# A change to a kernel

A Trainium2 kernel in Tile. Each change is traced through the code before it is run; then its result is given, and at the end why.

## The reference

~~~python
import jax, jax.numpy as jnp
from jax import lax
import numpy as np
D_MODEL = 1024
BATCH = 1
SEQ = 512
DEPTH = 1
N_ATTN_HEADS = 8
HEAD_DIM = 64
ATTN_WIDTH = N_ATTN_HEADS * HEAD_DIM
POOL_WIDTH = D_MODEL - ATTN_WIDTH
POOL_WINDOWS = (2, 4, 8, 16)
N_POOL_GROUPS = len(POOL_WINDOWS)
POOL_GROUP = POOL_WIDTH // N_POOL_GROUPS
IN_WIDTH = 3 * ATTN_WIDTH + POOL_WIDTH
MOBA_BLOCK = 256
MOBA_TOPK = 3
QUERY_CHUNK = 32
D_FF = 4 * D_MODEL
EPS = 1e-6
kernel_name = "hymba_moba_pool_sqrelu_block"
def _alibi_slopes(n_heads):
    return jnp.asarray(2.0 ** (-8.0 * np.arange(1, n_heads + 1) / n_heads), dtype=jnp.float32)
def rms_norm(x, g):
    xf = x.astype(jnp.float32)
    y = xf * lax.rsqrt(jnp.mean(xf * xf, axis=-1, keepdims=True) + EPS)
    return (y * g.astype(jnp.float32)).astype(x.dtype)
def moba_attention(q, k, v):
    B, H, S, Dh = q.shape
    nb = -(-S // MOBA_BLOCK)
    pad = nb * MOBA_BLOCK - S
    kp = jnp.pad(k, ((0, 0), (0, 0), (0, pad), (0, 0)))
    vp = jnp.pad(v, ((0, 0), (0, 0), (0, pad), (0, 0)))
    kb = kp.reshape(B, H, nb, MOBA_BLOCK, Dh)
    vb = vp.reshape(B, H, nb, MOBA_BLOCK, Dh)
    slopes = _alibi_slopes(H)
    scale = HEAD_DIM ** -0.5
    counts = jnp.asarray(np.clip(S - np.arange(nb) * MOBA_BLOCK, 1, MOBA_BLOCK), dtype=jnp.float32)
    kmean = kb.astype(jnp.float32).sum(axis=3) / counts[:, None]
    pos = jnp.arange(S)
    qblk = pos // MOBA_BLOCK
    gate = jnp.einsum('bhtd,bhnd->bhtn', q.astype(jnp.float32), kmean)
    past = jnp.arange(nb)[None, :] < qblk[:, None]
    gate = jnp.where(past[None, None], gate, -jnp.inf)
    n_sel = max(1, min(MOBA_TOPK, nb - 1))
    _, sel = lax.top_k(gate, n_sel)
    sel_valid = jnp.arange(n_sel)[None, :] < qblk[:, None]
    nc = S // QUERY_CHUNK
    qc = q.reshape(B, H, nc, QUERY_CHUNK, Dh).transpose(2, 0, 1, 3, 4)
    selc = sel.reshape(B, H, nc, QUERY_CHUNK, n_sel).transpose(2, 0, 1, 3, 4)
    validc = sel_valid.reshape(nc, QUERY_CHUNK, n_sel)
    bi = jnp.arange(B)[:, None, None, None]
    hi = jnp.arange(H)[None, :, None, None]
    blk_off = jnp.arange(MOBA_BLOCK)
    def chunk(args):
        c, q_c, sel_c, valid_c = args
        t = c * QUERY_CHUNK + jnp.arange(QUERY_CHUNK)
        own = t[0] // MOBA_BLOCK
        k_own = lax.dynamic_index_in_dim(kb, own, axis=2, keepdims=False)
        v_own = lax.dynamic_index_in_dim(vb, own, axis=2, keepdims=False)
        s_own = own * MOBA_BLOCK + blk_off
        sc_own = jnp.einsum('bhtd,bhsd->bhts', q_c, k_own).astype(jnp.float32) * scale
        dist_own = (t[:, None] - s_own[None, :]).astype(jnp.float32)
        sc_own = sc_own - slopes[:, None, None] * dist_own[None]
        sc_own = jnp.where((s_own[None, :] <= t[:, None])[None, None], sc_own, -jnp.inf)
        k_sel = kb[bi, hi, sel_c]
        v_sel = vb[bi, hi, sel_c]
        s_sel = sel_c[..., None] * MOBA_BLOCK + blk_off
        sc_sel = jnp.einsum('bhtd,bhtrsd->bhtrs', q_c, k_sel).astype(jnp.float32) * scale
        dist_sel = (t[None, None, :, None, None] - s_sel).astype(jnp.float32)
        sc_sel = sc_sel - slopes[None, :, None, None, None] * dist_sel
        sc_sel = jnp.where(valid_c[None, None, :, :, None], sc_sel, -jnp.inf)
        scores = jnp.concatenate(
            [sc_own, sc_sel.reshape(B, H, QUERY_CHUNK, n_sel * MOBA_BLOCK)], axis=-1)
        p = jax.nn.softmax(scores, axis=-1)
        p_own = p[..., :MOBA_BLOCK].astype(v.dtype)
        p_sel = p[..., MOBA_BLOCK:].reshape(B, H, QUERY_CHUNK, n_sel, MOBA_BLOCK).astype(v.dtype)
        out = (jnp.einsum('bhts,bhsd->bhtd', p_own, v_own)
               + jnp.einsum('bhtrs,bhtrsd->bhtd', p_sel, v_sel))
        return out.astype(q.dtype)
    out = lax.map(chunk, (jnp.arange(nc), qc, selc, validc))
    return out.transpose(1, 2, 0, 3, 4).reshape(B, H, S, Dh)
def multiscale_pool(u, w_pool, pool_scale):
    B, S, _ = u.shape
    ug = u.astype(jnp.float32).reshape(B, S, N_POOL_GROUPS, POOL_GROUP)
    cs = jnp.cumsum(ug, axis=1)
    pos = jnp.arange(S)
    outs = []
    for g, w in enumerate(POOL_WINDOWS):
        c = cs[:, :, g]
        prev = jnp.pad(c, ((0, 0), (w, 0), (0, 0)))[:, :S]
        cnt = jnp.minimum(pos + 1, w).astype(jnp.float32)[None, :, None]
        outs.append((c - prev) / cnt - ug[:, :, g])
    mixed = jnp.stack(outs, axis=2)
    y = jnp.einsum('bsgc,gcd->bsgd', mixed, w_pool.astype(jnp.float32))
    y = y.reshape(B, S, POOL_WIDTH) * pool_scale.astype(jnp.float32)
    return y.astype(u.dtype)
def setup_inputs(seed: int = 0) -> dict:
    key = jax.random.key(seed)
    ks = jax.random.split(key, 12)
    f32 = jnp.float32
    x = jax.random.normal(ks[0], (BATCH, SEQ, D_MODEL), f32)
    norm_mix = 1.0 + 0.02 * jax.random.normal(ks[1], (DEPTH, D_MODEL), f32)
    w_in = jax.random.normal(ks[2], (DEPTH, D_MODEL, IN_WIDTH), f32) * D_MODEL ** -0.5
    w_pool = jax.random.normal(ks[3], (DEPTH, N_POOL_GROUPS, POOL_GROUP, POOL_GROUP), f32) * POOL_GROUP ** -0.5
    pool_scale = 1.0 + 0.02 * jax.random.normal(ks[4], (DEPTH, POOL_WIDTH), f32)
    w_out = jax.random.normal(ks[5], (DEPTH, D_MODEL, D_MODEL), f32) * D_MODEL ** -0.5
    norm_mlp = 1.0 + 0.02 * jax.random.normal(ks[6], (DEPTH, D_MODEL), f32)
    w_up = jax.random.normal(ks[7], (DEPTH, D_MODEL, D_FF), f32) * D_MODEL ** -0.5
    w_down = jax.random.normal(ks[8], (DEPTH, D_FF, D_MODEL), f32) * D_FF ** -0.5
    norm_final = 1.0 + 0.02 * jax.random.normal(ks[9], (D_MODEL,), f32)
    return {"x": x, "norm_mix": norm_mix, "w_in": w_in, "w_pool": w_pool,
            "pool_scale": pool_scale, "w_out": w_out, "norm_mlp": norm_mlp,
            "w_up": w_up, "w_down": w_down, "norm_final": norm_final}
def reference(x, norm_mix, w_in, w_pool, pool_scale, w_out, norm_mlp, w_up, w_down, norm_final):
    B, S, _ = x.shape
    for l in range(DEPTH):
        h = rms_norm(x, norm_mix[l])
        proj = h @ w_in[l]
        q, k, v, u = jnp.split(proj, [ATTN_WIDTH, 2 * ATTN_WIDTH, 3 * ATTN_WIDTH], axis=-1)
        to_heads = lambda t: t.reshape(B, S, N_ATTN_HEADS, HEAD_DIM).transpose(0, 2, 1, 3)
        a = moba_attention(to_heads(q), to_heads(k), to_heads(v))
        a = a.transpose(0, 2, 1, 3).reshape(B, S, ATTN_WIDTH)
        p = multiscale_pool(u, w_pool[l], pool_scale[l])
        x = x + jnp.concatenate([a, p], axis=-1) @ w_out[l]
        h = rms_norm(x, norm_mlp[l])
        x = x + jnp.square(jax.nn.relu(h @ w_up[l])) @ w_down[l]
    return rms_norm(x, norm_final)
_drawn_inputs = setup_inputs
def setup_inputs(seed=0):
    import zlib
    import numpy as np
    out = dict(_drawn_inputs(seed))
    spreads = {}
    factors = {'norm_mix': 4.136, 'pool_scale': 13.818, 'norm_mlp': 10.974, 'norm_final': 8.157}
    for name, (base, spread) in spreads.items():
        noise = np.random.default_rng([zlib.crc32(name.encode()), seed]).standard_normal(out[name].shape)
        drawn = base * np.exp(spread * noise) if base else spread * noise
        out[name] = __import__('jax').numpy.asarray(drawn.astype(out[name].dtype))
    for name, factor in factors.items():
        out[name] = (out[name] * factor).astype(out[name].dtype)
    return out
~~~

## The kernel

This version passes the check below.

~~~python
from contextlib import ExitStack
import concourse.bass as bass
import concourse.tile as tile
from concourse import mybir
from concourse.masks import make_identity
from concourse._compat import with_exitstack
F32 = mybir.dt.float32
F32R = mybir.dt.float32r
AF = mybir.ActivationFunctionType
ALU = mybir.AluOpType
PSUM = bass.MemoryType.PSUM
P = 128
D = 1024
T = 512
NT = T // P
KD = D // P
DFF = 4096
NF = DFF // P
NH = 8
HD = 64
AW = NH * HD
NPAIR = NH // 2
WINDOWS = (2, 4, 8, 16)
PAD = 16
EPS = 1e-6
BIG = 3.0e38
LAST = 4
LAST_AT = (8, 10, 11, 13)
HALVED = 3
WARM = 11
RAW = 3
PAIRS = 14
def in_program_order(tc):
    last = {}
    for i in tc.nc.cur_bb.bb.instructions:
        if i.engine in last:
            tc.add_manual_dep(i, last[i.engine].name,
                              mybir.DependencyInfo(mybir.DependencyClass.NoSync, mybir.DependencyReason.DATA),
                              reason="program order")
        last[i.engine] = i
@with_exitstack
def hybrid_block(
    ctx: ExitStack,
    tc: tile.TileContext,
    x: bass.AP,
    norm_mix: bass.AP,
    w_in: bass.AP,
    w_pool: bass.AP,
    pool_scale: bass.AP,
    w_out: bass.AP,
    norm_mlp: bass.AP,
    w_up: bass.AP,
    w_down: bass.AP,
    norm_final: bass.AP,
    out: bass.AP,
):
    nc = tc.nc
    def as32(t):
        return t.bitcast(F32)
    def tok(t):
        return slice(t * P, (t + 1) * P)
    HALF = (slice(0, 512), slice(512, 1024))
    const = ctx.enter_context(tc.tile_pool(name="const", bufs=1))
    small = ctx.enter_context(tc.tile_pool(name="small", bufs=2))
    wp = ctx.enter_context(tc.tile_pool(name="wp", bufs=4))
    xp = ctx.enter_context(tc.tile_pool(name="xp", bufs=1))
    hp = ctx.enter_context(tc.tile_pool(name="hp", bufs=2))
    ps = ctx.enter_context(tc.tile_pool(name="ps", bufs=8, space=PSUM))
    def bank():
        return ps.tile([P, 512], F32, tag="bank", name="bank")
    w_in_v = w_in[0].rearrange("(kd p) f -> p kd f", p=P)
    w_up_v = w_up[0].rearrange("(kd p) f -> p kd f", p=P)
    def cols_of(view, c):
        return view[:, :, c:c + P], [KD, P]
    def rows_of(w, c):
        return w[0, c * P:(c + 1) * P, :], [D]
    PCH = (7, 6, 5, 4)
    chunks = [cols_of(w_in_v, 0), cols_of(w_in_v, AW), cols_of(w_in_v, 3 * AW + 3 * P)]
    for i in range(1, NPAIR):
        chunks += [cols_of(w_in_v, c) for c in (i * P, 3 * AW + (3 - i) * P, AW + i * P)]
    chunks += [rows_of(w_out, c) for c in PCH + (0, 1, 2, 3)]
    chunks += [cols_of(w_up_v, f * P) for f in range(NF)]
    scr = ctx.enter_context(tc.tile_pool(name="scr", bufs=1, space=bass.MemoryType.DRAM))
    t2_t1l = [scr.tile([P, D], F32, tag=f"ta{p}", name=f"ta{p}") for p in range(PAIRS)]
    t3_t1h = [scr.tile([P, D], F32, tag=f"tb{p}", name=f"tb{p}") for p in range(PAIRS)]
    steps = [(0, p, k) for p in range(PAIRS) for k in range(2)]
    for p in range(PAIRS):
        steps.append((1, p, 1))
        if p in LAST_AT:
            steps.append((2, LAST_AT.index(p), 0))
    LEFT, RIGHT = HALF
    def rows(f, cols=slice(None)):
        return w_down[0, f * P:(f + 1) * P, cols]
    for sweep, p, k in steps:
        if sweep == 2:
            parts = [(slice(None), rows(2 * PAIRS + p))]
        elif sweep == 0:
            parts = [(LEFT, rows(2 * p + k, LEFT)), (RIGHT, (t2_t1l, t3_t1h)[k][p][:, LEFT])]
        else:
            parts = [(slice(None), rows(2 * p + 1))]
        chunks.append((parts, [D]))
    raws, more = [], []
    def load():
        if chunks:
            src, shape = chunks.pop(0)
            if more and len(more) % (RAW + 1) == 0:
                raw = more[0].tile([P] + shape, F32, tag="raw", name="raw")
            else:
                raw = wp.tile([P] + shape, F32, tag="raw", name="raw", bufs=RAW)
            if more:
                more.append(None)
            for cols, part in src if isinstance(src, list) else [(slice(None), src)]:
                nc.sync.dma_start(raw[:, cols], part)
            raws.append((raw, shape))
    def split_into(hi, lo, src, sub=None):
        nc.scalar.copy(hi, src)
        (sub or nc.vector).tensor_sub(lo, src, as32(hi))
    def next_split(hi=None, lo=None, sub=None):
        raw, shape = raws.pop(0)
        if hi is None:
            hi = wp.tile([P] + shape, F32R, tag="whi", name="whi")
            lo = wp.tile([P] + shape, F32R, tag="wlo", name="wlo")
        split_into(hi, lo, raw, sub)
        load()
        return hi, lo
    ready = []
    def prefetch(n, sub=None):
        for _ in range(n):
            ready.append(next_split(sub=sub))
    x_t = [xp.tile([P, D], F32, tag=f"x{t}", name=f"x{t}") for t in range(NT)]
    for cols in HALF:
        nc.sync.dma_start(x_t[0][:, cols], x[0, tok(0), cols])
    def bcast_row(src):
        t = const.tile([P, D], F32, tag="grow", name="grow")
        nc.sync.dma_start(t, bass.AP(tensor=src.tensor, offset=src.offset, ap=[[0, P], [1, D]]))
        return t
    g_row = const.tile([1, D], F32, tag="grow", name="g_row")
    nc.scalar.dma_start(g_row, norm_mix)
    ident = const.tile([P, P], F32, name="ident")
    make_identity(nc, ident)
    mhalf = const.tile([P, 1], F32, name="mhalf")
    nc.vector.memset(mhalf, -0.5)
    ones = const.tile([1, P], F32, name="ones")
    nc.vector.memset(ones, 1.0)
    nc.scalar.activation(small.tile([P, 1], F32, tag="ms", name="warm"), mhalf, AF.Square)
    warm = bank()
    for _ in range(WARM):
        nc.tensor.transpose(warm[:, :P], ident, ident)
    g_mix = [bank() for _ in HALF]
    for k, cols in enumerate(HALF):
        nc.tensor.matmul(g_mix[k], lhsT=ones, rhs=g_row[:, cols], start=True, stop=True)
    def mm3(acc, a, b, first, last):
        nc.tensor.matmul(acc, lhsT=a[0], rhs=b[0], start=first, stop=False)
        nc.tensor.matmul(acc, lhsT=a[0], rhs=b[1], start=False, stop=False)
        nc.tensor.matmul(acc, lhsT=a[1], rhs=b[0], start=False, stop=last)
    def squares(src, dump, ss, k):
        nc.scalar.activation(dump, src, AF.Square, scale=1.0 / 32, accum_out=ss[:, k:k + 1])
    def mean_of(ss):
        ms = small.tile([P, 1], F32, tag="ms", name="ms")
        nc.vector.scalar_tensor_tensor(ms, ss[:, 0:1], EPS, ss[:, 1:2], op0=ALU.add, op1=ALU.add)
        return ms
    def rsqrt(ms):
        rstd = small.tile([P, 1], F32, tag="rstd", name="rstd")
        nc.gpsimd.tensor_tensor(rstd, ms, mhalf, op=ALU.pow)
        return rstd
    def turn_half(src):
        tp = bank()
        for j in range(4):
            nc.tensor.transpose(tp[:, tok(j)], src[:, tok(j)], ident)
        return tp
    def blocks(tp):
        return tp.rearrange("p (j c) -> p j c", c=P)
    mix = ExitStack()
    cp = mix.enter_context(tc.tile_pool(name="cp", bufs=1, reuse_waits="tile"))
    cat_h = [cp.tile([P, T], F32R, tag=f"ch{c}", name=f"ch{c}") for c in range(KD)]
    cat_l = [cp.tile([P, T], F32R, tag=f"cl{c}", name=f"cl{c}") for c in range(KD)]
    v_s = cp.tile([P, NT, NPAIR, 4, HD], F32R, name="v_s")
    def v_split(t, acc):
        split_into(v_s[:, t, :, 0:4:3, :], v_s[:, t, :, 1:3, :], acc.rearrange("p (i j d) -> p i j d", j=2, d=HD))
    h_h = [hp.tile([P, KD // 2, T], F32R, tag="hh", name="hh") for _ in range(2)]
    h_l = [hp.tile([P, KD // 2, T], F32R, tag="hl", name="hl") for _ in range(2)]
    def hT(kd, sl=slice(None)):
        return h_h[kd // 4][:, kd % 4, sl], h_l[kd // 4][:, kd % 4, sl]
    with tc.tile_pool(name="s1", bufs=1, reuse_waits="tile") as s1:
        wv_raw = []
        def wv_load():
            j = len(wv_raw)
            wv_raw.append(s1.tile([P, 2, AW], F32, tag=f"wvr{j}", name=f"wvr{j}"))
            nc.sync.dma_start(wv_raw[j], w_in_v[:, 2 * j:2 * j + 2, 2 * AW:3 * AW])
        wv_load()
        wv_load()
        nc.sync.dma_start(x_t[1], x[0, tok(1), :])
        wv_load()
        wv_load()
        for t in (2, 3):
            nc.sync.dma_start(x_t[t], x[0, tok(t), :])
        for _ in range(RAW):
            load()
        wv_h = [s1.tile([P, AW], F32R, tag=f"wvh{kd}", name=f"wvh{kd}") for kd in range(KD)]
        wv_l = [s1.tile([P, AW], F32R, tag=f"wvl{kd}", name=f"wvl{kd}") for kd in range(KD)]
        def wv_hi(copy, *kds):
            for kd in kds:
                copy(wv_h[kd], wv_raw[kd // 2][:, kd % 2, :])
        def wv_lo(eng, *kds):
            for kd in kds:
                eng.tensor_sub(wv_l[kd], wv_raw[kd // 2][:, kd % 2, :], as32(wv_h[kd]))
        def stats(t):
            xn = s1.tile([P, D], F32, tag="xn", name="xn", bufs=2)
            ss = small.tile([P, 3], F32, tag="ss", name="ss")
            for k, cols in enumerate(HALF):
                squares(x_t[t][:, cols], xn[:, cols], ss, k)
            return xn, rsqrt(mean_of(ss))
        def normed(t, xn, rstd, halves=(0, 1)):
            for k in halves:
                nc.vector.scalar_tensor_tensor(xn[:, HALF[k]], x_t[t][:, HALF[k]], rstd, g_mix[k], op0=ALU.mult,
                                               op1=ALU.mult)
        def turned_hi(t, tps, halves=(0, 1)):
            for k in halves:
                nc.scalar.copy(h_h[k][:, :, tok(t)], blocks(tps[k]))
        def turned_lo(t, tps, halves=(0, 1)):
            for k in halves:
                nc.vector.tensor_sub(h_l[k][:, :, tok(t)], blocks(tps[k]), as32(h_h[k][:, :, tok(t)]))
        def values(t, acc, kds, order=("hh", "lh", "hl")):
            for n, pq in enumerate(order):
                for kd in kds:
                    a = hT(kd, tok(t))["hl".index(pq[0])]
                    w = (wv_h, wv_l)["hl".index(pq[1])][kd]
                    nc.tensor.matmul(acc, lhsT=a, rhs=w, start=n == 0 and kd == 0, stop=n == 2 and kd == KD - 1)
        xn, rstd = stats(0)
        normed(0, xn, rstd, (0,))
        wv_hi(nc.vector.tensor_copy, 0, 1)
        normed(0, xn, rstd, (1,))
        tps = [turn_half(xn[:, cols]) for cols in HALF]
        wv_hi(nc.scalar.copy, 2)
        turned_hi(0, tps)
        wv_lo(nc.vector, 0)
        wv_lo(nc.gpsimd, 1)
        turned_lo(0, tps)
        accs = [bank() for _ in range(2)]
        values(0, accs[0], (0, 1), ("hh", "hl", "lh"))
        wv_hi(nc.scalar.copy, 3)
        wv_lo(nc.vector, 2)
        wv_lo(nc.gpsimd, 3)
        values(0, accs[0], (2, 3))
        xn, rstd = stats(1)
        wv_hi(nc.scalar.copy, 4, 5)
        wv_lo(nc.gpsimd, 4)
        normed(1, xn, rstd, (0,))
        wv_lo(nc.vector, 5)
        normed(1, xn, rstd, (1,))
        values(0, accs[0], (4, 5))
        wv_hi(nc.scalar.copy, 6, 7)
        wv_lo(nc.vector, 6)
        wv_lo(nc.gpsimd, 7)
        tps = [turn_half(xn[:, cols]) for cols in HALF]
        turned_hi(1, tps)
        turned_lo(1, tps)
        values(0, accs[0], (6, 7))
        for t in range(1, NT):
            if t + 1 < NT:
                xn, rstd = stats(t + 1)
                normed(t + 1, xn, rstd)
                accs.append(bank())
            v_split(t - 1, accs[t - 1])
            for kds in ((0, 1), (2, 3), (4, 5)):
                values(t, accs[t], kds)
            if t + 1 < NT:
                tps = [turn_half(xn[:, cols]) for cols in HALF]
                turned_hi(t + 1, tps)
                turned_lo(t + 1, tps)
            values(t, accs[t], (6, 7))
            prefetch(1)
        v_split(t, accs[t])
    attn = ExitStack()
    pp = attn.enter_context(tc.tile_pool(name="pp", bufs=2, reuse_waits="tile"))
    early = ExitStack()
    at = early.enter_context(tc.tile_pool(name="at", bufs=2, reuse_waits="tile"))
    dist = at.tile([P, T], F32, tag="dist", name="dist", bufs=1)
    nc.gpsimd.iota(dist, pattern=[[-1, T]], base=T - P, channel_multiplier=1,
                   allow_small_or_imprecise_dtypes=True)
    nc.gpsimd.affine_select(dist, dist, pattern=[[-1, T]], compare_op=ALU.is_ge, fill=BIG,
                            base=T - P, channel_multiplier=1)
    psc = const.tile([P, 4], F32, name="psc")
    nc.sync.dma_start(psc, pool_scale[0].rearrange("(g p) -> p g", p=P))
    rc = const.tile([P, 4, PAD], F32, name="rc")
    nc.gpsimd.iota(rc, pattern=[[0, 4], [1, PAD]], base=1, channel_multiplier=0,
                   allow_small_or_imprecise_dtypes=True)
    for g, w in enumerate(WINDOWS):
        nc.vector.tensor_scalar_min(rc[:, g, :], rc[:, g, :], float(w))
    nc.vector.reciprocal(rc, rc)
    def tables(i):
        tabs = []
        for j in range(2):
            tabs.append(at.tile([P, T], F32, tag="tab", name="tab"))
            nc.gpsimd.tensor_scalar_mul(tabs[j], dist, 2.0 ** (-8.0 * (2 * i + j + 1) / NH))
        return tabs
    def project():
        w = ready.pop(0)
        acc = bank()
        for kd in range(KD):
            mm3(acc, (w[0][:, kd, :], w[1][:, kd, :]), hT(kd), kd == 0, kd == KD - 1)
        return acc
    PART = ((slice(0, 64), slice(64, 128)), (slice(64, 128), slice(0, 64)))
    def queries(acc):
        heads = []
        for m, o in PART:
            qs = at.tile([P, T], F32R, tag="qs", name="qs")
            nc.scalar.activation(qs[m], acc[m], AF.Copy, scale=-0.125)
            nc.vector.scalar_tensor_tensor(qs[o], acc[m], -0.125, as32(qs[m]), op0=ALU.mult, op1=ALU.subtract)
            heads.append([qs])
        return heads
    def keys(heads, acc):
        for j, (m, o) in enumerate(PART):
            heads[j] += [at.tile([P, T], F32R, tag=k, name=k) for k in ("ka", "kb")]
            nc.scalar.copy(heads[j][1][m], acc[m])
        for j, (m, o) in enumerate(PART):
            ka, kb = heads[j][1:]
            nc.vector.tensor_sub(ka[o], acc[m], as32(ka[m]))
            nc.scalar.copy(kb[o], as32(ka[m]))
        for j, (m, o) in enumerate(PART):
            ka, kb = heads[j][1:]
            nc.vector.tensor_copy(kb[m], as32(ka[o]))
    GROUPS = ((0, 2), (1,), (3,))
    def softmax(heads, tabs):
        probs, sums = [[], []], []
        def scale(n):
            p, w, sm = sums[n]
            rs = small.tile([P, 1], F32, tag="rs", name="rs", bufs=4)
            nc.vector.reciprocal(rs, sm)
            nc.vector.tensor_scalar_mul(p[:, :w], p[:, :w], rs)
        for j in range(2):
            qs, ka, kb = heads[j]
            by_qi = {}
            for group in GROUPS:
                sc, at_col = bank(), 0
                for qi in group:
                    w = (qi + 1) * P
                    by_qi[qi] = sc[:, at_col:at_col + w]
                    at_col += w
                    for n, k in enumerate((ka, kb)):
                        nc.tensor.matmul(by_qi[qi], lhsT=qs[:, tok(qi)], rhs=k[:, :w], start=n == 0, stop=n == 1)
                for qi in group:
                    w = (qi + 1) * P
                    p = pp.tile([P, T], F32, tag="p", name="p", bufs=8)
                    mn = small.tile([P, 1], F32, tag="mn", name="mn", bufs=4)
                    sm = small.tile([P, 1], F32, tag="sm", name="sm", bufs=4)
                    nc.vector.tensor_tensor_reduce(out=p[:, :w], in0=by_qi[qi], in1=tabs[j][:, T - w:], scale=1.0,
                                                   scalar=BIG, op0=ALU.add, op1=ALU.min, accum_out=mn)
                    nc.scalar.activation(p[:, :w], p[:, :w], AF.Exp, scale=-1.0, bias=mn, accum_out=sm)
                    probs[j].append((qi, p))
                    sums.append((p, w, sm))
                    if len(sums) > 2:
                        scale(len(sums) - 3)
        scale(2 * NT - 2)
        scale(2 * NT - 1)
        return probs
    def turn(probs):
        pt_h = pp.tile([P, 13, P], F32R, tag="pth", name="pth")
        pt_l = pp.tile([P, 13, P], F32R, tag="ptl", name="ptl")
        probs = dict(probs)
        for group in GROUPS:
            tp, at_col, parts = bank(), 0, []
            for qi in group:
                w = (qi + 1) * P
                part = tp[:, at_col:at_col + w]
                at_col += w
                for kc in range(qi + 1):
                    nc.tensor.transpose(part[:, tok(kc)], probs[qi][:, tok(kc)], ident)
                bl = slice(qi, 4 * qi + 1, 3)
                parts.append((pt_h[:, bl, :], pt_l[:, bl, :], blocks(part)))
            for hi, lo, src in parts:
                nc.scalar.copy(hi, src)
            for hi, lo, src in parts:
                nc.vector.tensor_sub(lo, src, as32(hi))
        return pt_h, pt_l
    def attend(h, pt):
        i, j = divmod(h, 2)
        acc = bank()
        for kc in range(NT):
            bl = slice(4 * kc, 3 * kc + NT)
            v = v_s[:, kc, i, 2 * j:2 * j + 2, :].rearrange("p s d -> p (s d)")
            for n in range(2):
                nc.tensor.matmul(acc[:, kc * P:], lhsT=v, rhs=pt[n][:, bl, :], start=kc == 0 and n == 0,
                                 stop=kc == NT - 1 and n == 1)
        m, o = PART[j]
        fix = pp.tile([P, T], F32, tag="p", name="fix", bufs=8)
        nc.scalar.copy(cat_h[i][m], acc[m])
        nc.scalar.copy(fix[m], acc[o])
        nc.vector.tensor_sub(cat_l[i][m], acc[m], as32(cat_h[i][m]))
        def add_fix(eng):
            eng.tensor_tensor(cat_l[i][m], as32(cat_l[i][m]), fix[m], op=ALU.add)
        return add_fix
    def pool_sum(g, acc):
        n = PAD + T
        u = at.tile([P, n], F32, tag="u", name="u", bufs=1)
        nc.gpsimd.memset(u[:, :PAD], 0.0)
        nc.scalar.copy(u[:, PAD:], acc)
        wpl = at.tile([P, P], F32, tag="wpl", name="wpl", bufs=1)
        nc.sync.dma_start(wpl, w_pool[0, g])
        s, lo, step = u, 0, 1
        while step < WINDOWS[g]:
            nxt = at.tile([P, n], F32, tag="us", name="us")
            lo += step
            nc.gpsimd.tensor_tensor(nxt[:, lo:], s[:, lo:], s[:, lo - step:n - step], op=ALU.add)
            s, step = nxt, 2 * step
        return u, s, wpl
    def pool_mix(g, u, s, wpl):
        mx = at.tile([P, PAD + T], F32, tag="us", name="mx")
        nc.vector.scalar_tensor_tensor(mx[:, PAD:], s[:, PAD:], 1.0 / WINDOWS[g], u[:, PAD:], op0=ALU.mult,
                                       op1=ALU.subtract)
        nc.vector.tensor_mul(mx[:, :PAD], s[:, PAD:2 * PAD], rc[:, g, :])
        nc.vector.tensor_sub(mx[:, PAD:2 * PAD], mx[:, :PAD], u[:, PAD:2 * PAD])
        m_s = [at.tile([P, T], F32R, tag=f"mx{k}", name=f"mx{k}") for k in "hl"]
        w_s = [at.tile([P, P], F32R, tag=f"wpl{k}", name=f"wpl{k}") for k in "hl"]
        split_into(*m_s, mx[:, PAD:])
        split_into(*w_s, wpl)
        return w_s, m_s
    def pool_out(g, w_s, m_s):
        y = bank()
        mm3(y, w_s, m_s, True, True)
        c = 4 + g
        nc.scalar.activation(cat_h[c], y, AF.Copy, scale=psc[:, g:g + 1])
        nc.vector.scalar_tensor_tensor(cat_l[c], y, psc[:, g:g + 1], as32(cat_h[c]), op0=ALU.mult,
                                       op1=ALU.subtract)
    def out_tile(t, cs, ws, last_late, done=None):
        accs = [bank() for _ in HALF]
        def products(half, ns):
            for n in ns:
                c, w = cs[n], ws[n]
                mm3(accs[half], (cat_h[c][:, tok(t)], cat_l[c][:, tok(t)]),
                    (w[0][:, HALF[half]], w[1][:, HALF[half]]), n == 0, n == len(cs) - 1)
        if last_late:
            for half in range(2):
                products(half, range(3))
        for half in range(2):
            products(half, range(3 if last_late else 0, 4))
            nc.vector.tensor_add(x_t[t][:, HALF[half]], accs[half], x_t[t][:, HALF[half]])
            if done is not None:
                done(half)
    tabs = tables(0)
    heads = queries(project())
    prefetch(1)
    acc = project()
    keys(heads, acc)
    prefetch(1)
    acc = project()
    sums = pool_sum(3, acc)
    probs = softmax(heads, tabs)
    prefetch(1)
    for i in range(NPAIR - 1):
        g = 3 - i
        mean = pool_mix(g, *sums)
        acc = project()
        heads = queries(acc)
        prefetch(1)
        acc = project()
        sums = pool_sum(g - 1, acc)
        tabs = tables(i + 1)
        pt = [turn(p) for p in probs]
        prefetch(1, nc.vector if i < NPAIR - 2 else nc.gpsimd)
        acc = project()
        if i < NPAIR - 2:
            prefetch(1)
        else:
            prefetch(1, nc.gpsimd)
            before, mean = mean, pool_mix(0, *sums)
        keys(heads, acc)
        fixes = [attend(2 * i + j, pt[j]) for j in range(2)]
        pool_out(g, *(mean if i < NPAIR - 2 else before))
        if i == NPAIR - 2:
            pool_out(0, *mean)
            prefetch(1, nc.gpsimd)
        for fix in fixes:
            fix(nc.gpsimd)
        probs = softmax(heads, tabs)
    wo = [ready.pop(0) for _ in range(4)]
    g_mlp = bcast_row(norm_mlp)
    early.close()
    wa_pool = attn.enter_context(tc.tile_pool(name="wa", bufs=1, reuse_waits="tile"))
    wa = []
    def wa_split():
        c = len(wa)
        wa.append(next_split(wa_pool.tile([P, D], F32R, tag=f"wah{c}", name=f"wah{c}"),
                             wa_pool.tile([P, D], F32R, tag=f"wal{c}", name=f"wal{c}")))
    for t in range(NT):
        if t == NT // 2:
            pt = [turn(p) for p in probs]
        out_tile(t, PCH, wo, t == 0)
        wa_split()
    for j in range(2):
        attend(2 * (NPAIR - 1) + j, pt[j])(nc.vector)
    prefetch(2)
    h2_h = [hp.tile([P, KD // 2, T], F32R, tag="hh", name="hh") for _ in range(2)]
    h2_l = [hp.tile([P, KD // 2, T], F32R, tag="hl", name="hl") for _ in range(2)]
    def normed2(t, rstd):
        out = []
        for cols in HALF:
            xg = pp.tile([P, T], F32, tag="p", name="xg", bufs=8)
            nc.vector.scalar_tensor_tensor(xg, x_t[t][:, cols], rstd, g_mlp[:, cols], op0=ALU.mult, op1=ALU.mult)
            out.append(xg)
        return out
    def turn2(t, xg):
        for half in range(2):
            tp = turn_half(xg[half])
            split_into(h2_h[half][:, :, tok(t)], h2_l[half][:, :, tok(t)], blocks(tp))
    def h2T(kd, sl=slice(None)):
        return h2_h[kd // 4][:, kd % 4, sl], h2_l[kd // 4][:, kd % 4, sl]
    def up(acc, w, sl=slice(None)):
        for kd in range(KD):
            mm3(acc, (w[0][:, kd, :], w[1][:, kd, :]), h2T(kd, sl), kd == 0, kd == KD - 1)
    before = None
    for t in range(NT):
        ss = small.tile([P, 3], F32, tag="ss", name="ss")
        def done(half):
            squares(x_t[t][:, HALF[half]], pp.tile([P, T], F32, tag="p", name="sq", bufs=8), ss, half)
        out_tile(t, range(4), wa, t == 0, done)
        rstd = rsqrt(mean_of(ss))
        if before is not None:
            turn2(t - 1, before)
        before = normed2(t, rstd)
        if t == 0:
            prefetch(HALVED - 2)
    w_first = [ready.pop(0) for _ in range(HALVED)]
    first = []
    for n, w in enumerate(w_first):
        if n == HALVED - 1:
            turn2(NT - 1, before)
        first.append([bank(), bank()])
        up(first[-1][0][:, :T // 2], w, slice(0, T // 2))
    prefetch(1)
    attn.close()
    mix.close()
    sp = ctx.enter_context(tc.tile_pool(name="sp", bufs=1, reuse_waits="tile"))
    more += [sp] + [None] * RAW
    load()
    HT = T // 2
    pairs = [ExitStack(), ctx]
    a_p = [None] * PAIRS
    for half in (1, 0):
        ap = pairs[half].enter_context(tc.tile_pool(name=f"ap{half}", bufs=1, reuse_waits="tile"))
        for p in range(half * PAIRS // 2, (half + 1) * PAIRS // 2):
            a_p[p] = ap.tile([P, 6, HT], F32, tag=f"a{p}", name=f"a{p}")
    tsum = {}
    def t_load(p):
        r0, r1 = [sp.tile([P, D], F32R, tag=f"a{k}", name=f"r{k}", bufs=2) for k in "hl"]
        nc.sync.dma_start(as32(r0), rows(2 * p))
        nc.sync.dma_start(as32(r1[:, LEFT]), rows(2 * p + 1, RIGHT))
        tsum[p] = r0, r1
    def t_sums(p):
        r0, r1 = tsum[p]
        (b11, b12), b22 = [as32(r0[:, cols]) for cols in HALF], as32(r1[:, LEFT])
        nc.vector.tensor_add(b22, b22, b12)
        nc.vector.tensor_add(b12, b12, b11)
        nc.vector.tensor_add(b11, b11, b22)
        split_into(r1[:, RIGHT], r0[:, RIGHT], b12)
    def t_store(p):
        r0, r1 = tsum.pop(p)
        nc.sync.dma_start(t2_t1l[p], as32(r0))
        nc.sync.dma_start(t3_t1h[p], as32(r1))
    t1 = {}
    def t1_load(p):
        tile_ = hp.tile([P, 2, 2, T], F32R, tag=f"h{'hl'[p // 2 % 2]}", name="t1")
        for k in range(2):
            nc.sync.dma_start(as32(tile_[:, k, 0, :]), t3_t1h[p + k][:, RIGHT])
            nc.sync.dma_start(as32(tile_[:, k, 1, :]), t2_t1l[p + k][:, RIGHT])
            t1[p + k] = tile_[:, k, 0, :], tile_[:, k, 1, :]
    late = []
    def halves(v):
        return v.rearrange("p (s t) -> p s t", t=HT)
    def sqrelu(f, acc, ks=(0, 1)):
        n = len(ks)
        z = ap.tile([P, T], F32, tag="z", name="z")
        nc.scalar.activation(z[:, :n * HT], acc, AF.Relu)
        if f < 2 * PAIRS:
            at_slots = slice(3, 5) if f % 2 else slice(0, 3, 2)
            if n == 1:
                at_slot = (3 + ks[0]) if f % 2 else 2 * ks[0]
                at_slots = slice(at_slot, at_slot + 1)
            nc.vector.tensor_mul(a_p[f // 2][:, at_slots, :], halves(acc), halves(z[:, :n * HT]))
        else:
            nc.vector.tensor_mul(z, acc, z)
            late.append([sp.tile([P, T], F32R, tag=f"r{k}", name=f"r{k}", bufs=LAST) for k in "hl"])
            if f < NF - 1:
                split_into(*late[-1], z)
        return z
    def a_sums(p):
        a = a_p[p]
        nc.vector.tensor_sub(a[:, 5, :], a[:, 0, :], a[:, 2, :])
        nc.vector.tensor_sub(a[:, 2, :], a[:, 4, :], a[:, 2, :])
        nc.vector.tensor_add(a[:, 1, :], a[:, 0, :], a[:, 2, :])
    def s4(p):
        a = a_p[p]
        nc.vector.tensor_sub(a[:, 1, :], a[:, 3, :], a[:, 1, :])
    def a_split(p, sweep):
        a = a_p[p]
        n = 4 - sweep
        hi, lo = [sp.tile([P, 4, HT], F32R, tag=f"a{k}", name=f"a{k}", bufs=2) for k in "hl"]
        if sweep == 0:
            flat = a.rearrange("p s t -> p (s t)")
            src = bass.AP(tensor=flat.tensor, offset=flat.offset, ap=[flat.ap[0], [4 * HT, 2], [1, 2 * HT]])
            views = [v.rearrange("p (i j) t -> p i (j t)", j=2) for v in (hi, lo)]
        else:
            src = a[:, 1:4, :]
            views = [v[:, :n, :] for v in (hi, lo)]
        split_into(*views, src)
        return hi, lo
    def t4():
        r0, r1 = raws[0][0], raws[1][0]
        nc.vector.tensor_add(r1[:, LEFT], r1[:, LEFT], r0[:, RIGHT])
    w_last = []
    def advance():
        sweep, p, k = steps.pop(0)
        raw, shape = raws.pop(0)
        if sweep == 2:
            hi, lo = [mp.tile([P, D], F32R, tag=f"wl{k}{p}", name=f"wl{k}{p}") for k in "hl"]
            w_last.append((hi, lo))
        else:
            hi = wp.tile([P] + shape, F32R, tag="whi", name="whi")
            lo = wp.tile([P] + shape, F32R, tag="wlo", name="wlo")
            ready.append((hi, lo))
        split_into(hi, lo, raw)
        load()
    t_load(0)
    a_s = []
    for f in range(NF):
        p, odd = divmod(f, 2)
        if odd and p + 1 < PAIRS:
            t_load(p + 1)
        if f < HALVED:
            up(first[f][1][:, :T // 2], w_first[f], slice(T // 2, T))
            for k in range(2):
                sqrelu(f, first[f][k][:, :T // 2], (k,))
        else:
            acc = bank()
            up(acc, ready.pop(0))
            z = sqrelu(f, acc)
        if f < NF - 4:
            prefetch(1)
        else:
            if not odd:
                t4()
            advance()
        if f == 4:
            g_fin = bcast_row(norm_final)
        if odd and p < PAIRS:
            a_sums(p)
            t_sums(p)
        elif not odd and 0 < p <= PAIRS:
            t_store(p - 1)
        if f in (NF - 3, NF - 2):
            a_s.append(a_split(len(a_s), 0))
    banks = [[bank() for _ in range(2)] for _ in range(4)]
    m1, m6, m7, m4 = banks
    def half_of(k):
        return slice(k * P, (k + 1) * P)
    def product(accs, a, s, w, cols, first, last):
        for j in range(2):
            mm3(accs[j], (a[0][:, s, half_of(j)], a[1][:, s, half_of(j)]), (w[0][:, cols], w[1][:, cols]), first, last)
    def x_at(i, j, cols):
        return x_t[2 * i + j][:, HALF[cols]]
    y = [a_p[PAIRS // 2 + k][:, 4:6, :].rearrange("p s t -> p (s t)") for k in range(6)]
    for p in range(PAIRS):
        a, first, last = a_s.pop(0), p == 0, p == PAIRS - 1
        if last:
            s4(0)
            a_s.append(a_split(0, 1))
            s4(1)
        else:
            if steps[0][0] == 0:
                t4()
            if not first:
                a_s.append(a_split(p + 1, 0))
        w = ready.pop(0)
        product(m1, a, 0, w, LEFT, first, last)
        product(m6, a, 1, w, RIGHT, first, last)
        if last:
            for j in range(2):
                nc.scalar.copy(y[j], m1[j])
        advance()
        if last:
            for j in range(2):
                nc.vector.tensor_sub(y[2 + j], m6[j], y[j])
        w = ready.pop(0)
        product(m7, a, 3, w, RIGHT, first, last)
        product(m4, a, 2, w, LEFT, first, False)
        advance()
        if p == 1:
            split_into(*late[-1], z)
        if p % 2 and p < 8:
            t1_load(p - 1)
    for j in range(2):
        nc.vector.tensor_sub(y[4 + j], y[2 + j], m7[j])
    def add_y():
        for j in range(2):
            yield nc.vector.tensor_add(x_at(0, j, 0), x_at(0, j, 0), y[j])
            yield nc.vector.tensor_add(x_at(0, j, 1), x_at(0, j, 1), y[2 + j])
            yield nc.vector.tensor_sub(x_at(1, j, 0), x_at(1, j, 0), y[4 + j])
            yield nc.vector.tensor_add(x_at(1, j, 1), x_at(1, j, 1), y[4 + j])
    m2, m5, m3 = m1, m6, m7
    adds = add_y()
    for p in range(PAIRS):
        a, first, last = a_s.pop(0), p == 0, p == PAIRS - 1
        if p + 2 < PAIRS:
            s4(p + 2)
        for _ in range(2 if 0 < p < 4 else 1):
            if not first:
                next(adds, None)
        if not last:
            a_s.append(a_split(p + 1, 1))
        if p == PAIRS // 2 - 2:
            pairs[0].close()
            mp = ctx.enter_context(tc.tile_pool(name="mp", bufs=1, reuse_waits="tile"))
        w = ready.pop(0)
        product(m2, a, 2, w, LEFT, first, False)
        product(m5, a, 1, t1.pop(p), slice(None), first, last)
        product(m3, a, 0, w, RIGHT, first, False)
        while steps and (steps[0][0] == 2 or steps[0][1] <= p + 3):
            advance()
        if p % 2 and p + 7 < PAIRS:
            t1_load(p + 7)
    for i in range(2):
        for j in range(2):
            nc.vector.tensor_sub(x_at(i, j, 1), x_at(i, j, 1), m5[j])
    accs = [[m1[0], m3[0]], [m1[1], m3[1]], [m4[0], m5[0]], [m4[1], None]]
    def down(acc, r_s, w, t, cols, first, last):
        mm3(acc, (r_s[0][:, tok(t)], r_s[1][:, tok(t)]), (w[0][:, cols], w[1][:, cols]), first, last)
    def residual(acc, t, cols):
        nc.vector.tensor_add(x_t[t][:, cols], acc, x_t[t][:, cols])
    ops = list(zip(late, w_last))
    for t in range(NT):
        parts = [(cols, accs[t][k], (t, k) == (2, 1)) for k, cols in enumerate(HALF)]
        if t == NT - 1:
            parts[1:] = [(slice(512, 832), bank()[:, :320], True), (slice(832, 1024), bank()[:, :192], True)]
        ss = small.tile([P, 3], F32, tag="ss", name="ss")
        o = mp.tile([P, D], F32, tag="o", name="o", bufs=2)
        for k, (cols, acc, fresh) in enumerate(parts):
            for n, op in enumerate(ops):
                down(acc, *op, t, cols, fresh and n == 0, n == LAST - 1)
            residual(acc, t, cols)
            sq = mp.tile([P, T], F32, tag="sq", name="sq", bufs=1)
            squares(x_t[t][:, cols], sq[:, :cols.stop - cols.start], ss, k)
            eng = nc.gpsimd if t == NT - 1 and k < 2 else nc.vector
            eng.tensor_tensor(o[:, cols], x_t[t][:, cols], g_fin[:, cols], op=ALU.mult)
            if k == 1 and len(parts) == 3:
                nc.gpsimd.tensor_tensor(ss[:, 0:1], ss[:, 0:1], ss[:, 1:2], op=ALU.add)
        if len(parts) == 3:
            ms = mean_of(ss[:, 0:3:2])
        else:
            ms = mean_of(ss)
        rstd = rsqrt(ms)
        nc.scalar.activation(o[:, HALF[0]], o[:, HALF[0]], AF.Copy, scale=rstd)
        nc.vector.tensor_scalar_mul(o[:, HALF[1]], o[:, HALF[1]], rstd)
        for k, q in ((1, nc.sync), (0, nc.scalar)):
            q.dma_start(out[0, tok(t), HALF[k]], o[:, HALF[k]])
    in_program_order(tc)
_INS = ["x", "norm_mix", "w_in", "w_pool", "pool_scale", "w_out", "norm_mlp", "w_up", "w_down", "norm_final"]
_OUTS = [((1, T, D), "float32")]
def kernel(**inputs):
    import numpy as _np
    import concourse.bacc as _bacc
    import concourse.tile as _tile
    from concourse import mybir as _mybir
    from concourse.bass_utils import run_bass_kernel_spmd as _run
    nc = _bacc.Bacc("TRN2", target_bir_lowering=False, num_devices=1, dynamic_dma_scratch_size=1024)
    arrays, args = {}, []
    for name in _INS:
        a = _np.ascontiguousarray(inputs[name])
        arrays[f"in_{name}_dram"] = a
        args.append(nc.dram_tensor(f"in_{name}_dram", a.shape, _mybir.dt.from_np(a.dtype), kind="ExternalInput").ap())
    for i, (shape, dtype) in enumerate(_OUTS):
        dt = _mybir.dt.from_np(_np.dtype(dtype))
        args.append(nc.dram_tensor(f"out_{i}_dram", shape, dt, kind="ExternalOutput").ap())
    with _tile.TileContext(nc) as tc:
        hybrid_block(tc, *args)
    r = _run(nc, [arrays], core_ids=[0])
    got = tuple(r.results[0][f"out_{i}_dram"] for i in range(len(_OUTS)))
    return got[0]
~~~

## The check

Each version is built for the chip and then run in the instruction-level simulator with its race detector on. The run must end, and the outputs must be finite and agree with the reference within bounds. A version can fail by a data race, a semaphore race, a deadlock, NaN or inf, wrong values, a read of memory that it has not written, or a refusal by the build. The simulator fills memory that was never written with NaN and refuses most reads of bytes that still belong to an earlier tile. Tile gives a tile its slot at its first write; tiles of one tag take their slots in the order in which the code first writes them, while other ready work may be reordered; a deadlock over slots is found when the kernel is built. The race detector takes semaphore waits and drains, with what follows from them, as order. Queue order serves between TensorE's matmuls and transposes, except in the row-tile case below; on another engine it does not order a compute instruction's write after an earlier compute instruction's read, whatever the distance. It also counts as data races, when nothing orders them, two engines on one PSUM bank and 32-partition quadrant, reads included; two matmuls from different row tiles of one tiling mode into one bank and quadrant; and two Pool instructions in which different Q7 cores both read or both write the same 16 partitions, the cores being counted from each operand's start partition. A wait on an engine's compute instruction covers its earlier compute instructions. Most reads of SBUF or PSUM bytes last written under another tensor's name are refused, padding included.

## Change 1, to the kernel above

~~~diff
--- before.py
+++ after.py
@@ -24,12 +24,11 @@
 PAD = 16
 EPS = 1e-6
 BIG = 3.0e38
-LAST = 4
-LAST_AT = (8, 10, 11, 13)
 HALVED = 3
 WARM = 11
 RAW = 3
-PAIRS = 14
+PAIRS = NF // 2
+ENDING = 4
 def in_program_order(tc):
     last = {}
     for i in tc.nc.cur_bb.bb.instructions:
@@ -84,17 +83,12 @@
     t2_t1l = [scr.tile([P, D], F32, tag=f"ta{p}", name=f"ta{p}") for p in range(PAIRS)]
     t3_t1h = [scr.tile([P, D], F32, tag=f"tb{p}", name=f"tb{p}") for p in range(PAIRS)]
     steps = [(0, p, k) for p in range(PAIRS) for k in range(2)]
-    for p in range(PAIRS):
-        steps.append((1, p, 1))
-        if p in LAST_AT:
-            steps.append((2, LAST_AT.index(p), 0))
+    steps += [(1, p, 1) for p in range(PAIRS)]
     LEFT, RIGHT = HALF
     def rows(f, cols=slice(None)):
         return w_down[0, f * P:(f + 1) * P, cols]
     for sweep, p, k in steps:
-        if sweep == 2:
-            parts = [(slice(None), rows(2 * PAIRS + p))]
-        elif sweep == 0:
+        if sweep == 0:
             parts = [(LEFT, rows(2 * p + k, LEFT)), (RIGHT, (t2_t1l, t3_t1h)[k][p][:, LEFT])]
         else:
             parts = [(slice(None), rows(2 * p + 1))]
@@ -564,25 +558,17 @@
             nc.sync.dma_start(as32(tile_[:, k, 0, :]), t3_t1h[p + k][:, RIGHT])
             nc.sync.dma_start(as32(tile_[:, k, 1, :]), t2_t1l[p + k][:, RIGHT])
             t1[p + k] = tile_[:, k, 0, :], tile_[:, k, 1, :]
-    late = []
     def halves(v):
         return v.rearrange("p (s t) -> p s t", t=HT)
     def sqrelu(f, acc, ks=(0, 1)):
         n = len(ks)
         z = ap.tile([P, T], F32, tag="z", name="z")
         nc.scalar.activation(z[:, :n * HT], acc, AF.Relu)
-        if f < 2 * PAIRS:
-            at_slots = slice(3, 5) if f % 2 else slice(0, 3, 2)
-            if n == 1:
-                at_slot = (3 + ks[0]) if f % 2 else 2 * ks[0]
-                at_slots = slice(at_slot, at_slot + 1)
-            nc.vector.tensor_mul(a_p[f // 2][:, at_slots, :], halves(acc), halves(z[:, :n * HT]))
-        else:
-            nc.vector.tensor_mul(z, acc, z)
-            late.append([sp.tile([P, T], F32R, tag=f"r{k}", name=f"r{k}", bufs=LAST) for k in "hl"])
-            if f < NF - 1:
-                split_into(*late[-1], z)
-        return z
+        at_slots = slice(3, 5) if f % 2 else slice(0, 3, 2)
+        if n == 1:
+            at_slot = (3 + ks[0]) if f % 2 else 2 * ks[0]
+            at_slots = slice(at_slot, at_slot + 1)
+        nc.vector.tensor_mul(a_p[f // 2][:, at_slots, :], halves(acc), halves(z[:, :n * HT]))
     def a_sums(p):
         a = a_p[p]
         nc.vector.tensor_sub(a[:, 5, :], a[:, 0, :], a[:, 2, :])
@@ -594,7 +580,10 @@
     def a_split(p, sweep):
         a = a_p[p]
         n = 4 - sweep
-        hi, lo = [sp.tile([P, 4, HT], F32R, tag=f"a{k}", name=f"a{k}", bufs=2) for k in "hl"]
+        if sweep and p >= PAIRS - ENDING:
+            hi, lo = [mp.tile([P, 3, HT], F32R, tag=f"e{k}", name=f"e{k}", bufs=ENDING) for k in "hl"]
+        else:
+            hi, lo = [sp.tile([P, 4, HT], F32R, tag=f"a{k}", name=f"a{k}", bufs=2) for k in "hl"]
         if sweep == 0:
             flat = a.rearrange("p s t -> p (s t)")
             src = bass.AP(tensor=flat.tensor, offset=flat.offset, ap=[flat.ap[0], [4 * HT, 2], [1, 2 * HT]])
@@ -607,25 +596,25 @@
     def t4():
         r0, r1 = raws[0][0], raws[1][0]
         nc.vector.tensor_add(r1[:, LEFT], r1[:, LEFT], r0[:, RIGHT])
-    w_last = []
     def advance():
-        sweep, p, k = steps.pop(0)
+        steps.pop(0)
         raw, shape = raws.pop(0)
-        if sweep == 2:
-            hi, lo = [mp.tile([P, D], F32R, tag=f"wl{k}{p}", name=f"wl{k}{p}") for k in "hl"]
-            w_last.append((hi, lo))
-        else:
-            hi = wp.tile([P] + shape, F32R, tag="whi", name="whi")
-            lo = wp.tile([P] + shape, F32R, tag="wlo", name="wlo")
-            ready.append((hi, lo))
+        hi = wp.tile([P] + shape, F32R, tag="whi", name="whi")
+        lo = wp.tile([P] + shape, F32R, tag="wlo", name="wlo")
+        ready.append((hi, lo))
         split_into(hi, lo, raw)
         load()
+    sums_at = {1 + p * (NF - 4) // (PAIRS - 1): p for p in range(PAIRS)}
     t_load(0)
     a_s = []
     for f in range(NF):
         p, odd = divmod(f, 2)
-        if odd and p + 1 < PAIRS:
-            t_load(p + 1)
+        if f - 1 in sums_at:
+            t_store(sums_at[f - 1])
+        if f in sums_at and sums_at[f] + 1 < PAIRS:
+            t_load(sums_at[f] + 1)
+        if f == NF - 1:
+            a_s.append(a_split(1, 0))
         if f < HALVED:
             up(first[f][1][:, :T // 2], w_first[f], slice(T // 2, T))
             for k in range(2):
@@ -633,7 +622,7 @@
         else:
             acc = bank()
             up(acc, ready.pop(0))
-            z = sqrelu(f, acc)
+            sqrelu(f, acc)
         if f < NF - 4:
             prefetch(1)
         else:
@@ -642,13 +631,12 @@
             advance()
         if f == 4:
             g_fin = bcast_row(norm_final)
-        if odd and p < PAIRS:
+        if odd and p < PAIRS - 1:
             a_sums(p)
-            t_sums(p)
-        elif not odd and 0 < p <= PAIRS:
-            t_store(p - 1)
-        if f in (NF - 3, NF - 2):
-            a_s.append(a_split(len(a_s), 0))
+        if f in sums_at:
+            t_sums(sums_at[f])
+        if f == NF - 2:
+            a_s.append(a_split(0, 0))
     banks = [[bank() for _ in range(2)] for _ in range(4)]
     m1, m6, m7, m4 = banks
     def half_of(k):
@@ -682,10 +670,10 @@
                 nc.vector.tensor_sub(y[2 + j], m6[j], y[j])
         w = ready.pop(0)
         product(m7, a, 3, w, RIGHT, first, last)
-        product(m4, a, 2, w, LEFT, first, False)
+        product(m4, a, 2, w, LEFT, first, last)
         advance()
         if p == 1:
-            split_into(*late[-1], z)
+            a_sums(PAIRS - 1)
         if p % 2 and p < 8:
             t1_load(p - 1)
     for j in range(2):
@@ -694,10 +682,14 @@
         for j in range(2):
             yield nc.vector.tensor_add(x_at(0, j, 0), x_at(0, j, 0), y[j])
             yield nc.vector.tensor_add(x_at(0, j, 1), x_at(0, j, 1), y[2 + j])
+            yield nc.vector.tensor_add(x_at(1, j, 0), m4[j], x_at(1, j, 0))
             yield nc.vector.tensor_sub(x_at(1, j, 0), x_at(1, j, 0), y[4 + j])
             yield nc.vector.tensor_add(x_at(1, j, 1), x_at(1, j, 1), y[4 + j])
+    def one(acc, a, s, j, w, cols, first, last):
+        mm3(acc, (a[0][:, s, half_of(j)], a[1][:, s, half_of(j)]), (w[0][:, cols], w[1][:, cols]), first, last)
     m2, m5, m3 = m1, m6, m7
     adds = add_y()
+    ending = []
     for p in range(PAIRS):
         a, first, last = a_s.pop(0), p == 0, p == PAIRS - 1
         if p + 2 < PAIRS:
@@ -705,41 +697,48 @@
         for _ in range(2 if 0 < p < 4 else 1):
             if not first:
                 next(adds, None)
-        if not last:
+        if p == PAIRS // 2 - 2:
             a_s.append(a_split(p + 1, 1))
-        if p == PAIRS // 2 - 2:
             pairs[0].close()
             mp = ctx.enter_context(tc.tile_pool(name="mp", bufs=1, reuse_waits="tile"))
+        elif not last:
+            a_s.append(a_split(p + 1, 1))
         w = ready.pop(0)
-        product(m2, a, 2, w, LEFT, first, False)
-        product(m5, a, 1, t1.pop(p), slice(None), first, last)
-        product(m3, a, 0, w, RIGHT, first, False)
-        while steps and (steps[0][0] == 2 or steps[0][1] <= p + 3):
+        if p < PAIRS - ENDING:
+            product(m2, a, 2, w, LEFT, first, False)
+            product(m5, a, 1, t1.pop(p), slice(None), first, last)
+            for j in range(2):
+                one(m3[j], a, 0, j, w, RIGHT, first, j == 1 and p == PAIRS - ENDING - 1)
+        else:
+            product(m5, a, 1, t1.pop(p), slice(None), first, last)
+            ending.append((a, w))
+        while steps and steps[0][1] <= p + 3:
             advance()
         if p % 2 and p + 7 < PAIRS:
             t1_load(p + 7)
-    for i in range(2):
+    for i in (1, 0):
         for j in range(2):
             nc.vector.tensor_sub(x_at(i, j, 1), x_at(i, j, 1), m5[j])
-    accs = [[m1[0], m3[0]], [m1[1], m3[1]], [m4[0], m5[0]], [m4[1], None]]
-    def down(acc, r_s, w, t, cols, first, last):
-        mm3(acc, (r_s[0][:, tok(t)], r_s[1][:, tok(t)]), (w[0][:, cols], w[1][:, cols]), first, last)
+    nc.vector.tensor_add(x_at(0, 1, 1), m3[1], x_at(0, 1, 1))
     def residual(acc, t, cols):
         nc.vector.tensor_add(x_t[t][:, cols], acc, x_t[t][:, cols])
-    ops = list(zip(late, w_last))
-    for t in range(NT):
-        parts = [(cols, accs[t][k], (t, k) == (2, 1)) for k, cols in enumerate(HALF)]
-        if t == NT - 1:
-            parts[1:] = [(slice(512, 832), bank()[:, :320], True), (slice(832, 1024), bank()[:, :192], True)]
+    for t in (2, 3, 0, 1):
+        end = t == 1
+        parts = [(cols, None, False) for cols in HALF]
+        if t < 2:
+            parts = [(LEFT, m2[t], False), (RIGHT, m3[t], False)]
+        if end:
+            parts[1:] = [(slice(512, 832), m4[0][:, :320], True), (slice(832, 1024), m4[1][:, :192], True)]
         ss = small.tile([P, 3], F32, tag="ss", name="ss")
         o = mp.tile([P, D], F32, tag="o", name="o", bufs=2)
         for k, (cols, acc, fresh) in enumerate(parts):
-            for n, op in enumerate(ops):
-                down(acc, *op, t, cols, fresh and n == 0, n == LAST - 1)
-            residual(acc, t, cols)
+            if acc is not None:
+                for n, (a, w) in enumerate(ending):
+                    one(acc, a, 0 if k else 2, t, w, cols, fresh and n == 0, n == ENDING - 1)
+                residual(acc, t, cols)
             sq = mp.tile([P, T], F32, tag="sq", name="sq", bufs=1)
             squares(x_t[t][:, cols], sq[:, :cols.stop - cols.start], ss, k)
-            eng = nc.gpsimd if t == NT - 1 and k < 2 else nc.vector
+            eng = nc.gpsimd if end and k < 2 else nc.vector
             eng.tensor_tensor(o[:, cols], x_t[t][:, cols], g_fin[:, cols], op=ALU.mult)
             if k == 1 and len(parts) == 3:
                 nc.gpsimd.tensor_tensor(ss[:, 0:1], ss[:, 0:1], ss[:, 1:2], op=ALU.add)
~~~

### Trace

1. The hunks in order.
- Constants: `LAST` and `LAST_AT` go, `PAIRS = NF // 2` = 16, `ENDING = 4`.
- `steps`: 32 sweep-0 steps, then 16 sweep-1 steps; sweep 2 goes.
- `sqrelu`: every f now writes `a_p`; `late` (tags `rh`, `rl`) goes.
- `a_split`: sweep 1 with p >= 12 uses `mp` tags `eh`, `el`, 4 buffers, shape [P, 3, 256].
- `advance` always fills `whi`/`wlo`; `w_last` goes.
- The f loop places `t_load`, `t_sums` and `t_store` by `sums_at`; `a_split(1, 0)` moves to the start of f = 31 and `a_split(0, 0)` stays at the end of f = 30.
- Sweep 0: `m4` stops at its last pair; `a_sums(15)` runs at p == 1.
- `add_y` gains the m4 addition, and `one` is new.
- Sweep 1: for p >= 12 only m5 is computed, and (a, w) go to `ending`.
- Tail: tokens in order 2, 3, 0, 1, and `m4` banks reused for the last tile's right half.

2. Names. `NF` is defined above `PAIRS`. No printed line after the change uses `late`, `w_last`, `LAST` or the returned z. `a_split` closes over `mp`; its first use is `a_split(12, 1)` at sweep-1 p = 11, while `mp` is assigned at p = 6. The name is bound in time.

3. Do the B sums reach DRAM before they are read? `1 + p * 28 // 15` gives f = 1, 2, 4, 6, 8, 10, 12, 14, 15, 17, 19, 21, 23, 25, 27, 29 for p = 0..15. The store follows one f later, so pair 0 is stored at f = 2, pair 7 at f = 15 and pair 15 at f = 30. Four `w_up` chunks are split before the loop and four raws are outstanding, so `prefetch(1)` at f loads w_up f + 8, which is step f - 24. Step 0 is loaded at f = 24, step 4 at f = 28 and step 7 (pair 3) at f = 31. Step 30 (pair 15) is loaded when step 26 is popped, in sweep 0. Each store precedes its load in the code, so the dependency exists.

4. Slots of `ah`/`al` (2 buffers). `t_load(0)` and `t_load(1)` (f = 1) take both. At f = 2 `t_store(0)` stands above `t_load(2)`. At f = 4 `t_load(3)` needs pair 1's slot, stored at f = 3. The tight place is f = 14, 15: pair 8 is loaded at 14 into pair 6's slot (stored at 13), and at f = 15 `t_store(7)` comes just before `t_load(9)`. At the end `a_split(0, 0)` takes pair 14's slot (stored at f = 28), and `a_split(1, 0)` takes pair 15's, stored at f = 30. The code has `a_split(1, 0)` after that store.

5. Sweep-0 trips. At p = 0 a_s holds pair 1 after the pop and nothing is split. At p = 1 `a_split(2, 0)` takes pair 0's slot; at p = 14 it splits pair 15; at p = 15 `a_split(0, 1)` takes pair 14's. `t4` looks at step 4 + 2p: at p = 13 that is step 30 of sweep 0, at p = 14 step 32 of sweep 1, so `t4` stops correctly.

6. Is pair 15 ready without `a_sums` at f = 31? Slots 0, 2 come from f = 30 and 3, 4 from f = 31. `a_sums(PAIRS - 1)` at p == 1 writes slots 5, 2, 1. Its first reader is `a_split(15, 0)` at p = 14, and `s4(15)` is at sweep-1 p = 13. Every byte is written before it is read.

7. `y` now lies in slots 4, 5 of a_p[8..13], written at sweep-0 p = 15 or just after. Their last sweep-0 read is `a_split(13, 0)` at p = 12. Sweep 1 reads `a[:, 1:4, :]` and `s4` touches slots 1 and 3, so y stays intact. These tiles are in `ap1`, which stays open.

8. Closing `pairs[0]` at p = 6 frees a_p[0..7] and z. `a_split(7, 1)` runs before the close, and `s4(8)` addresses `ap1`. No later line reads a_p[0..7].

9. Space. `sp` loses 16384 bytes, the `ap` pools gain 2 x 6144 = 12288: 4096 less in all. `mp` holds 8 x 3072 + 8192 + 2048 = 34816 bytes against 8 x 6144 + 2048 = 51200 freed. After the close the sum is below the passing code's too.

10. Weight slots. Sweep 0 ends with the sweep-1 weights 0..3 in `ready`. At p = 1 weight 4 enters after weight 0 is finished. At p = 12 weight 15 enters while 12, 13 and 14 are held; it takes weight 11's slot, whose products were issued at p = 11. After that there is no step. The four `ending` weights thus exactly fill `whi` and `wlo`, with no fifth request. The four `e` tiles serve pairs 12..15 likewise, and `t_load` no longer competes for tag a.

11. `t1`. Sweep 0 loads 0, 2, 4, 6; sweep 1 loads 8, 10, 12, 14 at p = 1, 3, 5, 7 (7 + 7 = 14 < 16). Each load follows the last product of the pairs whose slot it takes, and pair 15 is covered by `t1_load(14)`.

12. Arithmetic. m5 sums all 16 pairs. m2 and m3 take p = 0..11, then `ending` adds 12..15 with slot 2 times LEFT and slot 0 times RIGHT, the same slots as `product`. m2 and m3[0] stay open until n == 3, with no new start flag between. m3[1] stops at p = 11 and is added explicitly to x_t[1]'s right half; its other four pairs go to `m4[0][:, :320]` and `m4[1][:, :192]` with a fresh start. The columns 512..832..1024 cover the half. x_t[2] and x_t[3] get m4 - y4 on the left and y4 - m5 on the right. `add_y` has ten yields; `next` is called 3 x 2 + 12 = 18 times, so all run.

13. PSUM. Eight banks for m1, m6, m7, m4 fill the tag and no further `bank()` follows. Is the reuse of m4 safe? The first writer is the tail's matmul, after `tensor_add(x_at(1, j, 0), m4[j], ...)` in the code on the same tile, so a wait is made. By the Trainium skill's PSUM page `first_mm` clears the whole bank's bits; no other group is open in m4's banks, while m2 and m3[0] have their own.

14. Operands. The new additions read one PSUM and one SBUF input, which VectorE allows. GpSimd receives only x_t, g_fin, o and ss, all SBUF. `o` has two buffers and `sq` one, each reused by Tile's waits. The part index for t = 1 still fills ss columns 0, 1, 2 before the mean.

15. Precision. Four more f blocks go through the Winograd sums with high and low parts kept. That adds little rounding, though the bound is not printed.

16. Weighing. No fault was met. The riskiest access is the tail's write to `m4[0]`/`m4[1]`, closed by the `add_y` read of `m4[j]`, which is exhausted before the tail; next is the f = 31 split, closed by `t_store(15)` at f = 30. The forecast is a pass.

Verdict before the run: it passes the check (chance of passing: 90 in 100).

### Result

The version passed the check. It also gave the right result on a Trainium2 chip.

## Why change 1 passed

A near version produced NaN or inf:

~~~text
NonfiniteError: ta0_75 has 65536 nan elements, 100%
~~~

From that version to this one:

~~~diff
--- before.py
+++ after.py
@@ -610,4 +610,6 @@
     for f in range(NF):
         p, odd = divmod(f, 2)
+        if f - 1 in sums_at:
+            t_store(sums_at[f - 1])
         if f in sums_at and sums_at[f] + 1 < PAIRS:
             t_load(sums_at[f] + 1)
@@ -634,6 +636,4 @@
         if f in sums_at:
             t_sums(sums_at[f])
-        elif f - 1 in sums_at:
-            t_store(sums_at[f - 1])
         if f == NF - 2:
             a_s.append(a_split(0, 0))
~~~

The easiest place to break is the new store schedule. `sums_at` holds f = 1, 2, 4, 6, 8, 10, 12, 14, 15, 17, 19, 21, 23, 25, 27, 29, so two pairs of neighbours are both keys: 1 and 2, and 14 and 15. At f = 2 and f = 15 the loop must sum one pair and store the one before.

Here `if f - 1 in sums_at:` stands alone at the head of the body, so `t_store(sums_at[f - 1])` runs for all 16 pairs, pair 0 at f = 2 and pair 7 at f = 15.

In the near version the store hung on `elif f - 1 in sums_at:` under `if f in sums_at:`. At f = 2 and f = 15 the first branch won, so `t_store(0)` and `t_store(7)` never ran. The message names `ta0_75`, likely `t2_t1l[0]`, with 65536 NaN elements. That is 128 x 512, the LEFT half, which fits step 0's load into raw's RIGHT columns, issued at f = 24. Pair 7's buffers would have been unwritten too (not run past the first error).

The deciding rule comes from the code's control flow and the checker's stated NaN fill. Standing first, the store also precedes the `t_load` that requests the tile's slot.

The trace in hindsight. The forecast was right. Step 3 decided it: it listed the 16 keys and placed the stores of pair 0 at f = 2 and pair 7 at f = 15, the two that the near version lost. Step 4 then put each store above the load that takes its slot.

Step 14 is false in "GpSimd receives only x_t, g_fin, o and ss": the tail also calls `rsqrt(ms)`, which gives GpSimd `ms`, `mhalf` and `rstd`. These are SBUF tiles, so legality is unaffected. Step 1 is false in "`a_split(0, 0)` stays at the end of f = 30": the code before ran it at the end of f = 29 (`if f in (NF - 3, NF - 2)`) and `a_split(1, 0)` at the end of f = 30, so both moved later. Step 4 uses the new places, so its slot order still holds.

The result settles step 15's doubt about the unprinted bound: sixteen pairs through the sums stay within it.

To carry over. When a per-iteration store is moved to a computed schedule, list the schedule's keys and look for neighbours: a store one trip behind its sum must not share an if/elif with the next sum. Count that every DRAM scratch tile read later gets its store.
